# A change to a kernel

A Trainium2 kernel in raw Bass for eight cores. Each change is traced through the code before it is run; then its result is given, and at the end why.

## The inputs

From the reference program:

~~~python
D_MODEL = 1024
BATCH = 8
SEQ = 8192
DEPTH = 1
DEC_BATCH = 16
DEC_SEQ = 32
PAST_LEN = 1024
CHUNK = 64
EPS = 1e-6
D_INNER = 2 * D_MODEL
M_HEAD_DIM = 64
M_HEADS = D_INNER // M_HEAD_DIM
M_GROUPS = 4
M_HPG = M_HEADS // M_GROUPS
D_STATE = 128
CONV_W = 4
CONV_DIM = D_INNER + 2 * M_GROUPS * D_STATE
A_HEADS = 16
A_KV = 4
A_REP = A_HEADS // A_KV
A_HEAD_DIM = 64
A_WIDTH = A_HEADS * A_HEAD_DIM
WINDOW = 128
BAND = WINDOW // CHUNK
ROT_DIM = A_HEAD_DIM // 4
ROPE_THETA = 500000.0
ATTN_ROWS = min(WINDOW, PAST_LEN)
D_FF = 2816
IN_SIZES = (D_INNER, CONV_DIM, M_HEADS, A_WIDTH, A_KV * A_HEAD_DIM, A_KV * A_HEAD_DIM, D_MODEL, D_MODEL)
D_IN_PROJ = sum(IN_SIZES)
IN_SPLITS = tuple(int(s) for s in np.cumsum(IN_SIZES)[:-1])
def setup_inputs(seed: int = 0) -> dict:
    key = jax.random.key(seed)
    ks = iter(jax.random.split(key, 32))
    f32 = jnp.float32
    def nrm(shape, scale):
        return jax.random.normal(next(ks), shape, f32) * scale
    def gain(shape):
        return 1.0 + nrm(shape, 0.02)
    dt_u = jax.random.uniform(next(ks), (DEPTH, M_HEADS), f32)
    dt0 = jnp.exp(dt_u * (math.log(0.1) - math.log(0.001)) + math.log(0.001))
    dt_bias = dt0 + jnp.log(-jnp.expm1(-dt0))
    a_log = jnp.log(jax.random.uniform(next(ks), (DEPTH, M_HEADS), f32, minval=1.0, maxval=16.0))
    return {
        'x_prompt': nrm((BATCH, SEQ, D_MODEL), 1.0),
        'x_sample': nrm((DEC_BATCH, DEC_SEQ, D_MODEL), 1.0),
        'state_conv': nrm((DEPTH, DEC_BATCH, CONV_W - 1, CONV_DIM), 1.0),
        'state_ssm': nrm((DEPTH, DEC_BATCH, M_HEADS, M_HEAD_DIM, D_STATE), 0.1),
        'cache_k': nrm((DEPTH, DEC_BATCH, ATTN_ROWS, A_KV, A_HEAD_DIM), 1.0),
        'cache_v': nrm((DEPTH, DEC_BATCH, ATTN_ROWS, A_KV, A_HEAD_DIM), 1.0),
        'ffn1_pre_g': gain((DEPTH, D_MODEL)),
        'ffn1_w_gu': nrm((DEPTH, D_MODEL, 2 * D_FF), D_MODEL ** -0.5),
        'ffn1_w_down': nrm((DEPTH, D_FF, D_MODEL), D_FF ** -0.5),
        'ffn1_post_g': gain((DEPTH, D_MODEL)),
        'mix_pre_g': gain((DEPTH, D_MODEL)),
        'w_in': nrm((DEPTH, D_MODEL, D_IN_PROJ), D_MODEL ** -0.5),
        'conv_w': nrm((DEPTH, CONV_W, CONV_DIM), CONV_W ** -0.5),
        'conv_b': nrm((DEPTH, CONV_DIM), 0.02),
        'dt_bias': dt_bias,
        'a_log': a_log,
        'd_skip': gain((DEPTH, M_HEADS)),
        'm_norm_g': gain((DEPTH, D_INNER)),
        'attn_sink': nrm((DEPTH, A_HEADS), 1.0),
        'w_br_m': nrm((DEPTH, D_INNER, D_MODEL), D_INNER ** -0.5),
        'w_br_a': nrm((DEPTH, A_WIDTH, D_MODEL), A_WIDTH ** -0.5),
        'w_o': nrm((DEPTH, D_MODEL, D_MODEL), D_MODEL ** -0.5),
        'mix_post_g': gain((DEPTH, D_MODEL)),
        'ffn2_pre_g': gain((DEPTH, D_MODEL)),
        'ffn2_w_gu': nrm((DEPTH, D_MODEL, 2 * D_FF), D_MODEL ** -0.5),
        'ffn2_w_down': nrm((DEPTH, D_FF, D_MODEL), D_FF ** -0.5),
        'ffn2_post_g': gain((DEPTH, D_MODEL)),
    }
~~~

## The kernel

This version passes the check below. Parts that the changes do not touch are left out, as marked.

~~~python
import contextlib
import math
import numpy as np
import ml_dtypes
import concourse.bass as bass
import concourse.mybir as mybir
from concourse.bass_utils import run_bass_kernel_spmd
F32 = mybir.dt.float32
BF16 = mybir.dt.bfloat16
AF = mybir.ActivationFunctionType
ALU = mybir.AluOpType
AX = mybir.AxisListType
P = 128
D = 1024
DFF = 2816
DI = 2048
CONV = 3072
NH = 32
HP = 64
NS = 128
NG = 4
KC = 8
FC = 22
DINP = 8736
EPS = 1e-6
PAST_LEN = 1024
ROT = 16
THETA = 500000.0
OFF_Z, OFF_XBC, OFF_DT, OFF_Q, OFF_K, OFF_V, OFF_GM, OFF_GA = 0, 2048, 5120, 5152, 6176, 6432, 6688, 7712
ENGS = ("pe", "act", "dve", "pool", "sp")
class Buf:
    __slots__ = ("name", "last_w", "readers", "excl")
    def __init__(self, name="", pending=None):
        self.name = name
        self.excl = False
        self.last_w = None
        self.readers = list(pending) if pending else []
# ... lines 38 to 41 left out
class DmaKey:
    def __init__(self, sem, grouped=False):
        self.sem = sem
        self.n = 0
        self.grouped = grouped
PE_GHZ = 2.4
SEM_NS = 70.0
DMA_BPNS = 300.0
CAST_BPNS = 95.0
TABLE_NS = 1400.0
NONPE = {"mix": 0.5}
BOOST = {"ffn": 0.0}
HEAD = {"ringA": 0.3, "ringB": 0.3, "xio": 0.3, "cast": 100.0, "mix": 0.05}
WINDOW = {"cast": 100000, "ringA": 100, "ringB": 100, "xio": 100, "mix": 600, "ffn": 600}
TABS = {
# ... lines 57 to 59 left out
def hpush(h, x):
    h.append(x)
    i = len(h) - 1
    while i > 0:
        p = (i - 1) >> 1
        if h[p] <= x:
            break
        h[i] = h[p]
        i = p
    h[i] = x
# ... lines 70 to 87 left out
def free_elems(ap):
    n = 1
    for d in ap.shape[1:]:
        n *= d
    return n
class Rec:
    def __init__(self, nc):
        self.nc = nc
        self.ops = []
        self.lane = "mix"
        self.cyc = 0
        self.streams = {e: [] for e in ENGS}
        self.sems = {e: nc.alloc_semaphore("sem_" + e) for e in ENGS}
        self.final_keys = []
    def key(self, name, grouped=False):
        self.nk = getattr(self, "nk", 0) + 1
        return DmaKey(self.nc.alloc_semaphore("dk%d_%s" % (self.nk, name)), grouped)
    def op(self, eng, method, reads, writes, *args, key=None, **kwargs):
        o = Op()
        o.eng = eng
        o.fn = (method, args, kwargs)
        o.key = key
        o.is_dma = key is not None
        o.sig = False
        o.count = None
        o.seq = len(self.ops)
        o.lane = self.lane
        o.cyc = self.cyc
        o.users = []
        o.vc = None
        if key is not None:
            key.n += 1
            o.ord = key.n
        deps = {}
        ex = [b for b in reads if b.excl]
        if ex:
            writes = list(writes) + [b for b in ex if b not in writes]
        def add(d, kind):
            if d is o:
                return
            w = d.is_dma or not (d.eng == eng and not o.is_dma and eng == "pe")
            c = deps.get(d.seq)
            if c is None or (w and not c[1]):
                deps[d.seq] = (d, w)
        for b in reads:
            if b.last_w is not None:
                add(b.last_w, "raw")
        for b in writes:
            if b.last_w is not None:
                add(b.last_w, "waw")
            for r in b.readers:
                add(r, "war")
        o.deps = list(deps.values())
        for b in reads:
            b.readers.append(o)
        for b in writes:
            b.last_w = o
            b.readers = []
        self.cost(o)
        self.ops.append(o)
        return o
    def cost(self, o):
        m, a, kw = o.fn
# ... lines 151 to 189 left out
    def pending(bufs):
        out = {}
        for b in bufs:
            for d in ([b.last_w] if b.last_w is not None else []) + b.readers:
                out[d.seq] = d
        return list(out.values())
# ... lines 196 to 226 left out
        def push(o):
            if pos[o.seq] >= oldest[o.lane] + WINDOW[o.lane]:
                hpush(parked[o.lane], (pos[o.seq], o.seq))
            else:
                hpush(future[o.eng], (o.ready, o.seq))
# ... lines 232 to 432 left out
    def __init__(self, ap, nb=1, name=""):
        self.ap = ap
        self.span = None
        self.b = [Buf(name) for _ in range(nb)]
    def renew(self, pending):
        self.b = [Buf("", pending) for _ in self.b]
def prod(xs):
    r = 1
    for x in xs:
        r *= x
    return r
# ... lines 444 to 449 left out
DN_GROUPS = ((0, 8), (8, 8), (16, 6))
NPS_MIX = 4
NXB = 4
PRO = 9
VW = 72
def build(n_prompt, NB, n_samp=2, samp_len=32, stages="all"):
    nc = bass.Bass("TRN2", target_bir_lowering=False)
    R = Rec(nc)
    TMAX = 128 * NB
    nt = n_prompt // TMAX
    assert nt * TMAX == n_prompt
    NPOSX = n_prompt + n_samp * samp_len
    def din(name, shape, dt=F32):
        return nc.dram_tensor(name, list(shape), dt, kind="ExternalInput").ap()
    def dout(name, shape, dt=F32):
        return nc.dram_tensor(name, list(shape), dt, kind="ExternalOutput").ap()
# ... lines 466 to 477 left out
    NPAR = PAR["_n"]
    params_d = din("params", [P, NPAR])
    NCB = CB["_n"]
# ... lines 481 to 493 left out
    def out_key(name):
        k = R.key(name)
        R.final_keys.append(k)
        return k
    def sb(name, shape, dt=F32):
        return nc.alloc_sbuf_tensor(name, list(shape), dt)
    def tt(name, shape, dt=F32, nb=1):
        t = sb(name, shape, dt)
        return TT(t[:], nb, name)
    class Arena:
        def __init__(self, name, nbytes):
            self.t = sb(name, [P, nbytes // 2], BF16)
            self.nbytes = nbytes
            self.off = 0
            self.hi = 0
        def carve(self, shape, dt, nb=1, name=""):
            nel = prod(shape[1:])
            esz = 2 if dt == BF16 else 4
            nbytes = (nel * esz + 31) // 32 * 32
            assert self.off + nbytes <= self.nbytes, (name, self.off, nbytes, self.nbytes)
            a = self.t[:, self.off // 2:(self.off + nel * esz) // 2]
            self.off += nbytes
            self.hi = max(self.hi, self.off)
            if dt == F32:
                a = a.bitcast(F32)
            if len(shape) == 3:
                a = a.rearrange("p (a b) -> p a b", b=shape[2])
            elif len(shape) == 4:
                a = a.rearrange("p (a b c) -> p a b c", b=shape[2], c=shape[3])
            t_ = TT(a, nb, name)
            t_.span = (self.off - nbytes, self.off)
            return t_
    par = tt("par_sb", [P, NPAR])
    cbf = tt("cbf_sb", [P, NCB], BF16)
# ... lines 528 to 530 left out
    def pv(name):
        o, n = PAR[name]
        return par.ap[:, o:o + n]
    def cv_(name):
        o, n = CB[name]
        return cbf.ap[:, o:o + n]
    ident = cv_("ident")
# ... lines 538 to 548 left out
    dskip = pv("dskip")
    negcol = pv("negcol")
# ... lines 551 to 557 left out
    class PsPool:
        def __init__(self):
            self.banks = []
            for i in range(8):
                t = nc.alloc_psum_tensor("ps%d" % i, [P, 512], F32)
                tb = TT(t[:], 1, "ps%d" % i)
                tb.bf = t[:].bitcast(BF16)
                tb.b[0].excl = True
                tb.home = "mix" if i < NPS_MIX else "ffn"
                self.banks.append(tb)
            self.free = {h: [x for x in self.banks if x.home == h] for h in ("mix", "ffn")}
        def next(self):
            return self.free[R.lane].pop(0)
        def rel(self, *bs):
            for b in bs:
                self.free[b.home].append(b)
    psum = PsPool()
    @contextlib.contextmanager
    def lane(name):
        was = R.lane
        R.lane = name
        yield
        R.lane = was
    SLOT = 4096
    units = {}
    unit_defs = {}
    NCK = 12
# ... lines 585 to 588 left out
    def def_unit(name, n, srcs, grp):
        unit_defs[name] = (n, srcs, grp)
        unit_order.append(name)
    def make_unit(name):
        n, srcs, grp = unit_defs[name]
        d = nc.dram_tensor("wb_" + name, [P, n], BF16, kind="Internal").ap()
        bs = []
        for dv, src in srcs:
            b = Buf(name)
            ci = cast_i[0] % NCK
            cast_i[0] += 1
            with lane("cast"):
                R.op("pool", "dma_start", [], [b, cast_dummy[ci]], out=dv(d), in_=src, key=cast_keys[ci])
            bs.append(b)
        units[name] = (d, bs, n)
    def get_unit(name):
        return units[name]
    def kcview(w, c0, ncols):
        return w.rearrange("(kc p) n -> p kc n", p=P)[:, :, c0:c0 + ncols]
    def v3(k):
        return lambda d: d.rearrange("p (k n) -> p k n", k=k)
# ... lines 610 to 642 left out
    def prepass(seq):
        for name in seq:
            if name not in units:
                make_unit(name)
    def ffn_unit_seq(f):
        s_ = []
        for u in range(11):
            s_.append("gu%d_%d" % (f, u))
        for half in range(2):
            for gi in range(3):
                s_.append("dn%d_%d_%d" % (f, half, gi))
        return s_
# ... lines 655 to 674 left out
    def make_resident(name, slot):
        n, srcs, grp = unit_defs[name]
        d = nc.dram_tensor("wb_" + name, [P, n], BF16, kind="Internal").ap()
        for dv, src in srcs:
            ci = cast_i[0] % NCK
            cast_i[0] += 1
            with lane("cast"):
                R.op("pool", "dma_start", [], slot.b + [cast_dummy[ci]], out=dv(slot.ap[:, 0:n]), in_=src, key=cast_keys[ci])
        res[name] = slot
        units[name] = (d, [Buf(name)], n)
    def keep_resident(name):
        d, bs, n = units[name]
        with lane("xio"):
            R.op("sp", "dma_start", res[name].b, bs, out=d, in_=res[name].ap[:, 0:n], key=R.key("keep%d" % len(kept)))
        kept.append(name)
    kept = []
    class WStream:
        def __init__(self, name, nslot):
            self.seq = []
            self.lane = "ring" + name
            self.issued = 0
            self.cons = 0
            self.nslot = nslot
            self.look = nslot - 1
            self.ring = [tt("wslot%s%d" % (name, i), [P, SLOT], BF16) for i in range(nslot)]
            self.keys = [R.key("ring%s%d" % (name, i)) for i in range(nslot)]
        def _issue(self):
            i = self.issued
            d, bs, n = get_unit(self.seq[i])
            slot = self.ring[i % self.nslot]
            with lane(self.lane):
                R.op("sp", "dma_start", bs, slot.b, out=slot.ap[:, 0:n], in_=d, key=self.keys[i % self.nslot])
            self.issued += 1
        def acquire(self, name, hold=0):
            i = self.cons
            assert self.seq[i] == name, (self.seq[i], name)
            while self.issued < min(len(self.seq), i + 1 + self.look - hold):
                self._issue()
            self.cons += 1
            return self.ring[i % self.nslot]
# ... lines 715 to 756 left out
        for bi, k in enumerate(tl.blocks):
# ... lines 758 to 762 left out
        tl.nb = len(tl.blocks)
    wsA = WStream("A", 3)
    wsB = WStream("B", 2)
    NBX = max(NB, n_samp)
    NPRO = min(PRO, nt)
    mx = Arena("mx", MX_BYTES[NB])
    static = []
    def cv_tt(name, shape, dt=F32, nb=1):
        t = mx.carve(shape, dt, nb, name)
        static.append(t)
        return t
# ... lines 774 to 781 left out
        def __init__(self, nm, width, mk):
            self.junk = mk("junk" + nm, [P, width], BF16)
            self.etmp = tt("etmp" + nm, [P, 512], F32)
            self.stat = [tt("stat%s%d" % (nm, i), [P, 8], F32) for i in range(4)]
            self.i = 0
        def new_stat(self):
            s_ = self.stat[self.i % 4]
            self.i += 1
            return s_
    scrA = Scr("A", 2048, cv_tt)
    scrB = Scr("B", 1024, tt)
    x1_d = nc.dram_tensor("x1_d", [NPRO * TMAX, D], F32, kind="Internal").ap()
    x1_keys = [R.key("x1s%d" % i) for i in range(NXB)]
    x1_done = {}
    def load_x(ti):
        tl = tiles[ti]
        xb = x_bufs[ti % NXB]
        src = tl.src
        rd = []
        if ti in x1_done:
            src, rd = x1_done[ti]
        with lane("xio"):
            R.op("sp", "dma_start", rd, xb.b, out=xb.ap[0:tl.n, 0:tl.nb, :], in_=src, key=x_keys[ti % NXB])
    def spill_x(ti):
        xb = x_bufs[ti % NXB]
        dst = x1_d[ti * TMAX:(ti + 1) * TMAX, :].rearrange("(b p) d -> p b d", p=128)
        b = Buf("x1")
        with lane("xio"):
            R.op("sp", "dma_start", xb.b, [b], out=dst, in_=xb.ap, key=x1_keys[ti % NXB])
        x1_done[ti] = (dst, [b])
    def store_x(ti):
        tl = tiles[ti]
        xb = x_bufs[ti % NXB]
        with lane("xio"):
            R.op("sp", "dma_start", xb.b, [], out=tl.dst, in_=xb.ap[0:tl.n, 0:tl.nb, :], key=xst_keys[ti % NXB])
    pro = [False]
    def rstd_from(ssq_ap, n, st, col, dim, extra, eps=EPS):
        e2 = float(extra) ** 2
        c = st.ap[0:n, col:col + 1]
        if pro[0]:
            R.op("dve", "tensor_scalar", st.b, st.b, out=c, in0=ssq_ap, scalar1=1.0 / (dim * e2), scalar2=eps / e2, op0=ALU.mult, op1=ALU.add)
            R.op("act", "activation", st.b, st.b, out=c, in_=c, func=AF.Sqrt)
            R.op("dve", "reciprocal", st.b, st.b, out=c, in_=c)
            return
        R.op("pool", "tensor_scalar", st.b, st.b, out=c, in0=ssq_ap, scalar1=1.0 / (dim * e2), scalar2=eps / e2, op0=ALU.mult, op1=ALU.add)
        R.op("pool", "tensor_tensor", st.b + dconst.b, st.b, out=c, in0=c, in1=dconst.ap[0:n, 48:49], op=ALU.pow)
    def norm_T(tl, xb, g_ap, dst, scr):
        for k in tl.blocks:
# ... lines 830 to 844 left out
            psum.rel(ps)
    def post_norm_add(xb, k, accs, g_ap, scale, scr, eps=EPS):
        n = k.n
        st = scr.new_stat()
# ... lines 849 to 860 left out
    def ffn_w(name):
        return res[name] if pro[0] else wsB.acquire(name)
    def ffn_norm(tl, xb, f):
        norm_T(tl, xb, gpre[f], xnT, scrB)
    def ffn_up(tl, xb, f):
        T = tl.T
        for u in range(11):
            slot = ffn_w("gu%d_%d" % (f, u))
            wv = slot.ap.rearrange("p (kc gu jj c) -> p kc gu jj c", kc=KC, gu=2, jj=2)
            for jj in range(2):
# ... lines 871 to 877 left out
                s = sg[j % 2]
                R.op("act", "activation", gps.b, s.b, out=s.ap[:, 0:T], in_=gps.ap[:, 0:T], func=AF.Tanh, scale=0.5)
                R.op("dve", "scalar_tensor_tensor", gps.b + s.b, s.b, out=s.ap[:, 0:T], in0=s.ap[:, 0:T], scalar=1.0, in1=gps.ap[:, 0:T],
                     op0=ALU.add, op1=ALU.mult)
                R.op("dve", "scalar_tensor_tensor", ups.b + s.b, [hT.b[j]], out=hT.ap[:, j, 0:T], in0=s.ap[:, 0:T], scalar=0.5, in1=ups.ap[:, 0:T],
                     op0=ALU.mult, op1=ALU.mult)
                psum.rel(gps, ups)
    def ffn_down(tl, xb, f):
        accs = [[psum.next() for _ in tl.blocks] for _ in range(2)]
        for half in range(2):
            for gi, (k0, nk) in enumerate(DN_GROUPS):
                slot = ffn_w("dn%d_%d_%d" % (f, half, gi))
                wv = slot.ap[:, 0:nk * 512].rearrange("p (k n) -> p k n", k=nk)
                for kk in range(nk):
                    kc = k0 + kk
                    for k in tl.blocks:
                        R.op("pe", "matmul", slot.b + [hT.b[kc]], accs[half][k.bi].b, accs[half][k.bi].ap[0:k.n, :],
                             lhsT=hT.ap[:, kc, k.col0:k.col0 + k.n], rhs=wv[:, kk, :], start=(kc == 0), stop=(kc == FC - 1))
        for k in tl.blocks:
            a2 = [accs[0][k.bi], accs[1][k.bi]]
            post_norm_add(xb, k, a2, gpost[f], 0.5, scrB)
            psum.rel(*a2)
    do_mix = stages in ("all", "mix")
    if do_mix:
        for si, s in enumerate([prompt] + samp):
            s.halo = tt("halo%d" % si, [P, 3, 24], F32)
        hbufs = [(cv_tt("hTa", [P, DI], F32, nb=4), cv_tt("hTa_bf", [P, DI], BF16, nb=4))]
        prompt.h, prompt.hbf = hbufs[0]
        for i, s in enumerate(samp):
            s.h, s.hbf = hbufs[0]
        kT_all = cv_tt("kT_all", [P, 2, (NB + 1) * 128], BF16, nb=NB + 1)
        v_all = cv_tt("v_all", [P, NB + 1, 4, VW], BF16, nb=NB + 1)
        YG = cv_tt("yg", [P, DI], F32, nb=4)
        CS = cv_tt("cs_sb", [P, 2, TMAX], F32)
        ymT = mx.carve([P, 16, TMAX], BF16, nb=NBX, name="ymT")
        PREW = max(3 + TMAX, n_samp * (3 + samp_len))
        pre = [mx.carve([P, PREW], F32, name="pre") for _ in range(2)]
        acc = [mx.carve([P, TMAX], F32, name="acc") for _ in range(2)]
        xc = [mx.carve([P, TMAX], BF16, name="xc") for _ in range(2)]
        xh_tok = mx.carve([P, NBX, DI], BF16, nb=NBX, name="xh_tok")
        B_tok = mx.carve([P, NBX, 512], BF16, nb=NBX, name="B_tok")
        BT = mx.carve([P, 4, TMAX], BF16, name="BT")
        CT = mx.carve([P, 4, TMAX], BF16, name="CT")
        dtw = mx.carve([P, NBX, 32], F32, nb=NBX, name="dtw")
        dtA = mx.carve([P, NBX, 32], BF16, nb=NBX, name="dtA")
        base = mx.off
        zs = mx.carve([P, NBX, DI], BF16, nb=NBX, name="zs")
        xdt = mx.carve([P, 1024], BF16, nb=2, name="xdt")
        xdtw = mx.carve([P, 1024], BF16, nb=2, name="xdtw")
        rhs1 = [mx.carve([P, 8, 128], BF16, name="rhs1") for _ in range(2)]
        xd = mx.carve([P, 1024], BF16, nb=2, name="xd")
        Eb = [mx.carve([P, 8, 128], BF16, name="E") for _ in range(2)]
        Gm = [mx.carve([P, 8, 128], BF16, name="G") for _ in range(2)]
        cbm = mx.carve([P, 4, 128], BF16, name="cbm")
        t1 = [mx.carve([P, 512], F32, name="t1") for _ in range(1)] * 2
        t2 = [mx.carve([P, 512], F32, name="t2") for _ in range(2)]
        eacs = mx.carve([P, 64], F32, name="eacs")
        SSDB = [zs, xdt, xdtw] + rhs1 + [xd] + Eb + Gm + [cbm, t1[0]] + t2 + [eacs]
        yg = YG
        yn = scrA.junk
        hstage_ap = yg.ap.rearrange("p (c n) -> p c n", n=128)
        kvout0 = scrA.etmp.ap[:, 0:256], scrA.etmp.b
        kvout1 = scrA.etmp.ap[:, 256:512], scrA.etmp.b
        cs = CS
        mx.off = base
        gates = [mx.carve([P, 8, TMAX], BF16, nb=8, name="gate%d" % i) for i in range(2)]
        qT = mx.carve([P, 8, TMAX], BF16, nb=8, name="qT")
        attnT = mx.carve([P, 8, TMAX], BF16, nb=NBX, name="attnT")
        rt1 = [mx.carve([P, TMAX], F32, name="rt1") for _ in range(2)]
        rt2 = [mx.carve([P, TMAX], F32, name="rt2") for _ in range(2)]
        qb = [mx.carve([P, TMAX], BF16, name="qb") for _ in range(2)]
        den = [mx.carve([P, 8], F32, name="den") for _ in range(2)]
        mid_ = mx.off
        mixf = mx.carve([P, 8, TMAX], F32, nb=8, name="mixf")
        mx.off = mid_
        PT = [mx.carve([P, 4, 128], BF16, name="PT") for _ in range(4)]
        attn_tok = [mx.carve([P, 1024], BF16, name="attn_tok") for _ in range(2)]
        mx.off = base
        krot_f = mx.carve([P, 4, 128], F32, name="krot_f")
        bt = rt1
        mixedT = qT
        ATTB = [krot_f, qT, attnT] + rt1 + rt2 + qb + den + PT + attn_tok
        arena_all = SSDB + ATTB + gates + [mixf]
        static += [ymT] + pre + acc + xc + [xh_tok, B_tok, BT, CT, dtw, dtA]
        cs_key = R.key("cs")
        misc_keys = {}
        def misc_out(name, reads, **kw):
            k = out_key("o_" + name)
            R.op("sp", "dma_start", reads, [], key=k, **kw)
        def enter(to):
            was = [(t_.span, t_.b) for t_ in arena_all]
            for t_ in to:
                lo, hi = t_.span
                t_.renew(Rec.pending([b for (l, h), bs in was if l < hi and lo < h for b in bs]))
        def bc3(ap2, a, b_):
            return ap2.unsqueeze(2).to_broadcast([ap2.shape[0], a, b_])
        def bcm(ap2, a, b_):
            return ap2.unsqueeze(1).to_broadcast([ap2.shape[0], a, b_])
        def lkey(nm):
            return R.key(nm)
        def load_halo(k):
            s = k.seq
            stg = scrA.etmp
            R.op("sp", "dma_start", [], stg.b, out=stg.ap[0:72, 0:128], in_=st_conv[k.sidx].rearrange("r (c p) -> (r c) p", p=P), key=lkey("lh%d" % k.sidx))
            ps = psum.next()
            R.op("pe", "transpose", stg.b + par.b, ps.b, ps.ap[:, 0:72], stg.ap[0:72, 0:128], identf[0:72, 0:72])
            R.op("act", "activation", ps.b, s.halo.b, out=s.halo.ap.rearrange("p r c -> p (r c)"), in_=ps.ap[:, 0:72], func=AF.Copy)
            psum.rel(ps)
        def load_seq_state_ssm(k):
            s = k.seq
            b = k.sidx
            R.op("sp", "dma_start", [], yg.b, out=hstage_ap, in_=st_ssm[b].rearrange("(c p) n -> p c n", p=P), key=lkey("ls%d" % b))
            for c4 in range(4):
                ps = psum.next()
                pv4 = ps.ap.rearrange("p (a b) -> p a b", b=128)
                for cc in range(4):
                    c = c4 * 4 + cc
                    R.op("pe", "transpose", [yg.b[c4]] + par.b, ps.b, pv4[:, cc, :], hstage_ap[:, c, :], identf)
                R.op("act", "activation", ps.b, [s.h.b[c4]], out=s.h.ap[:, c4 * 512:(c4 + 1) * 512], in_=ps.ap, func=AF.Copy)
                R.op("dve", "tensor_scalar", ps.b, [s.hbf.b[c4]], out=s.hbf.ap[:, c4 * 512:(c4 + 1) * 512], in0=ps.ap, scalar1=1.0, scalar2=None, op0=ALU.mult)
# ... lines 998 to 1038 left out
        def m1_xbc(tl):
            T = tl.T
# ... lines 1041 to 1045 left out
            def views(c):
                pr = pre[c % 2]
                prv = pr.ap[:, 0:nruns * W3].rearrange("p (r w) -> p r w", w=W3)
                ac = acc[c % 2]
                acv = ac.ap[:, 0:T].rearrange("p (r w) -> p r w", w=ln)
                if c < 16:
                    dap, dbufs = xc[c % 2].ap[:, 0:T], xc[c % 2].b
                elif c < 20:
                    dap, dbufs = BT.ap[:, c - 16, 0:T], BT.b
                else:
                    dap, dbufs = CT.ap[:, c - 20, 0:T], CT.b
                return pr, prv, ac, acv, dap, dbufs
# ... lines 1058 to 1076 left out
            def s2(c):
                pr, prv, ac, acv, dap, dbufs = views(c)
                for j in range(3):
                    R.op("dve", "scalar_tensor_tensor", pr.b + par.b + ac.b, ac.b, out=acv, in0=prv[:, :, j:j + ln],
                         scalar=convw[:, c * 4 + j:c * 4 + j + 1], in1=acv, op0=ALU.mult, op1=ALU.add)
                R.op("act", "activation", ac.b + par.b, dbufs, out=dap, in_=ac.ap[:, 0:T], func=AF.Silu)
# ... lines 1083 to 1105 left out
        def m2_dtv_z(tl):
# ... lines 1107 to 1120 left out
            for u in range(4):
                slot = wsA.acquire("z%d" % u)
                wv = slot.ap.rearrange("p (k n) -> p k n", k=KC)
                for k in tl.blocks:
                    ps = psum.next()
                    for kc in range(KC):
                        R.op("pe", "matmul", slot.b + [uT.b[k.bi]], ps.b, ps.ap[0:n, :], lhsT=uT.ap[:, kc, k.col0:k.col0 + n], rhs=wv[:, kc, :],
                             start=(kc == 0), stop=(kc == KC - 1))
                    R.op("act", "activation", ps.b, [zs.b[k.bi]], out=zs.ap[0:n, k.bi, u * 512:(u + 1) * 512], in_=ps.ap[0:n, :], func=AF.Silu)
                    psum.rel(ps)
        def m3_ssd(tl, k, mid=None):
            L = k.n
# ... lines 1133 to 1135 left out
            dA = dtA.ap[0:L, bi, :]
            v3_ = lambda ap: ap.rearrange("p (h c) -> p h c", c=64)
            ps_s = psum.next()
            R.op("pe", "matmul", [dtA.b[bi]] + cbf.b, ps_s.b, ps_s.ap[0:L, 0:32], lhsT=tri[0:L, 0:L], rhs=dA, start=True, stop=True)
            R.op("pe", "matmul", [dtA.b[bi]] + cbf.b, ps_s.b, ps_s.ap[:, 32:64], lhsT=ones[0:L, :], rhs=dA, start=True, stop=True)
            R.op("act", "activation", ps_s.b, eacs.b, out=eacs.ap[0:L, 0:32], in_=ps_s.ap[0:L, 0:32], func=AF.Exp)
            R.op("act", "activation", ps_s.b, eacs.b, out=eacs.ap[:, 32:64], in_=ps_s.ap[:, 32:64], func=AF.Exp)
            psum.rel(ps_s)
            decay = eacs.ap[:, 32:64]
            ps_cb = psum.next()
            pcb = ps_cb.ap.rearrange("p (g l) -> p g l", l=128)
            for g in range(4):
                R.op("pe", "matmul", BT.b + CT.b, ps_cb.b, pcb[0:L, g, 0:L], lhsT=BT.ap[:, g, c0:c0 + L], rhs=CT.ap[:, g, c0:c0 + L], start=True, stop=True)
            R.op("dve", "tensor_tensor", ps_cb.b + cbf.b, cbm.b, out=cbm.ap[0:L, :, 0:L], in0=pcb[0:L, :, 0:L], in1=bcm(tri[0:L, 0:L], 4, L), op=ALU.mult)
            psum.rel(ps_cb)
            def stA(g):
                r1 = rhs1[g % 2]
                E = Eb[g % 2]
                gs = slice(g * 512, (g + 1) * 512)
                g2 = slice((g % 2) * 512, (g % 2 + 1) * 512)
                R.op("pool", "tensor_tensor", [dtA.b[bi]] + cbf.b, r1.b, out=r1.ap[0:L, :, 0:L], in0=bc3(dA[:, 8 * g:8 * g + 8], 8, L),
                     in1=bcm(tri[0:L, 0:L], 8, L), op=ALU.mult)
                R.op("pool", "tensor_tensor", [xh_tok.b[bi], dtw.b[bi]], [xdt.b[g % 2]], out=v3_(xdt.ap[0:L, g2]),
                     in0=v3_(xh_tok.ap[0:L, bi, gs]), in1=bc3(dtw.ap[0:L, bi, 8 * g:8 * g + 8], 8, 64), op=ALU.mult)
                R.op("dve", "tensor_tensor", [xh_tok.b[bi]] + par.b, [xd.b[g % 2]], out=v3_(xd.ap[0:L, g2]),
                     in0=v3_(xh_tok.ap[0:L, bi, gs]), in1=bc3(dskip[0:L, 8 * g:8 * g + 8], 8, 64), op=ALU.mult)
                for hh in range(2):
                    ps = psum.next()
                    pv_ = ps.ap.rearrange("p (h l) -> p h l", l=128)[0:L, :, 0:L]
                    if L == 128:
                        R.op("pe", "matmul", r1.b + cbf.b, ps.b, ps.ap[:, :], lhsT=trs[0:L, 0:L], rhs=r1.ap[0:L, 4 * hh:4 * hh + 4, :].rearrange("p h l -> p (h l)"),
                             start=True, stop=True)
                    else:
                        for h4 in range(4):
                            R.op("pe", "matmul", r1.b + cbf.b, ps.b, pv_[:, h4, :], lhsT=trs[0:L, 0:L], rhs=r1.ap[0:L, 4 * hh + h4, 0:L], start=True, stop=True)
                    R.op("act", "activation", ps.b, E.b, out=E.ap[0:L, 4 * hh:4 * hh + 4, 0:L], in_=pv_, func=AF.Exp)
                    psum.rel(ps)
                R.op("pool", "tensor_tensor", [xdt.b[g % 2]] + E.b, [xdtw.b[g % 2]], out=v3_(xdtw.ap[0:L, g2]), in0=v3_(xdt.ap[0:L, g2]),
                     in1=E.ap[0:L, :, L - 1:L].to_broadcast([L, 8, 64]), op=ALU.mult)
            def stB(g):
                E = Eb[g % 2]
                G_ = Gm[g % 2]
                R.op("dve", "tensor_tensor", E.b + cbm.b, G_.b, out=G_.ap[0:L, :, 0:L], in0=E.ap[0:L, :, 0:L], in1=bcm(cbm.ap[0:L, g, 0:L], 8, L), op=ALU.mult)
                y_ps = psum.next()
                R.op("pe", "matmul", [xd.b[g % 2]] + cbf.b, y_ps.b, y_ps.ap[0:L, :], lhsT=ident[0:L, 0:L], rhs=xd.ap[0:L, (g % 2) * 512:(g % 2 + 1) * 512], start=True, stop=False)
                for h in range(8):
                    hh_ = 8 * g + h
                    R.op("pe", "matmul", G_.b + [xdt.b[g % 2]], y_ps.b, y_ps.ap[0:L, h * 64:(h + 1) * 64], lhsT=G_.ap[0:L, h, 0:L], rhs=xdt.ap[0:L, (hh_ % 16) * 64:(hh_ % 16 + 1) * 64],
                         start=False, stop=(h == 7))
                yi_ps = psum.next()
                R.op("pe", "matmul", CT.b + [s.hbf.b[g]], yi_ps.b, yi_ps.ap[0:L, :], lhsT=CT.ap[:, g, c0:c0 + L], rhs=s.hbf.ap[:, g * 512:(g + 1) * 512],
                     start=True, stop=True)
                a1 = t1[0]
                a2 = t2[g % 2]
                R.op("dve", "tensor_tensor", yi_ps.b + eacs.b, a1.b, out=v3_(a1.ap[0:L, :]), in0=v3_(yi_ps.ap[0:L, :]), in1=bc3(eacs.ap[0:L, 8 * g:8 * g + 8], 8, 64),
                     op=ALU.mult)
                R.op("dve", "tensor_tensor", y_ps.b + a1.b, a2.b, out=a2.ap[0:L, :], in0=y_ps.ap[0:L, :], in1=a1.ap[0:L, :], op=ALU.add)
                psum.rel(y_ps, yi_ps)
                R.op("pool", "tensor_tensor", a2.b + [zs.b[bi]], [yg.b[g]], out=yg.ap[0:L, g * 512:(g + 1) * 512], in0=a2.ap[0:L, :],
                     in1=zs.ap[0:L, bi, g * 512:(g + 1) * 512], op=ALU.mult)
            def stC(g):
                S_ps = psum.next()
                R.op("pe", "matmul", [B_tok.b[bi], xdtw.b[g % 2]], S_ps.b, S_ps.ap[:, :], lhsT=B_tok.ap[0:L, bi, g * 128:(g + 1) * 128],
                     rhs=xdtw.ap[0:L, (g % 2) * 512:(g % 2 + 1) * 512], start=True, stop=True)
                hsl = s.h.ap[:, g * 512:(g + 1) * 512]
                R.op("pool", "tensor_tensor", [s.h.b[g]] + eacs.b, [s.h.b[g]], out=v3_(hsl), in0=v3_(hsl), in1=bc3(decay[:, 8 * g:8 * g + 8], 8, 64), op=ALU.mult)
                R.op("dve", "tensor_tensor", [s.h.b[g]] + S_ps.b, [s.h.b[g]], out=hsl, in0=S_ps.ap[:, :], in1=hsl, op=ALU.add)
                psum.rel(S_ps)
                R.op("act", "activation", [s.h.b[g]], [s.hbf.b[g]], out=s.hbf.ap[:, g * 512:(g + 1) * 512], in_=hsl, func=AF.Copy)
            stA(0)
            if mid is not None:
                mid()
            for g in range(4):
# ... lines 1209 to 1212 left out
        def m3_norm(tl, k):
            L = k.n
            c0 = k.col0
            bi = k.bi
            st = scrA.new_stat()
            R.op("act", "activation", yg.b, scrA.junk.b + st.b, out=scrA.junk.ap[0:L, 0:DI], in_=yg.ap[0:L, :], func=AF.Square, accum_out=st.ap[0:L, 0:1])
            rstd_from(st.ap[0:L, 0:1], L, st, 1, DI, 1.0)
            R.op("act", "activation", yg.b + st.b, yn.b, out=yn.ap[0:L, :], in_=yg.ap[0:L, :], func=AF.Copy, scale=st.ap[0:L, 1:2])
            for i in range(2):
                ps = psum.next()
                ptv = ps.bf.rearrange("p (a b) -> p a b", b=128)
                for cc in range(8):
                    c = 8 * i + cc
                    R.op("pe", "transpose", yn.b + cbf.b, ps.b, ptv[:, cc, 0:L], yn.ap[0:L, c * 128:(c + 1) * 128], ident[0:L, 0:L])
                R.op("dve", "tensor_tensor", ps.b + par.b, [ymT.b[bi]], out=ymT.ap[:, 8 * i:8 * i + 8, c0:c0 + L], in0=ptv[:, :, 0:L],
                     in1=bc3(gmn[:, 8 * i:8 * i + 8], 8, L), op=ALU.mult)
                psum.rel(ps)
        def rope(ps, T, i, dst_ap, dst_bufs, kout_j=None):
            q_b = qb[i % 2]
            a1 = rt1[i % 2]
            a2 = rt2[i % 2]
            R.op("act", "activation", ps.b, q_b.b, out=q_b.ap[:, 0:T], in_=ps.ap[:, 0:T], func=AF.Copy)
            sw = psum.next()
            R.op("pe", "matmul", q_b.b + cbf.b, sw.b, sw.ap[:, 0:T], lhsT=rm, rhs=q_b.ap[:, 0:T], start=True, stop=True)
            R.op("dve", "tensor_tensor", ps.b + cs.b, a1.b, out=a1.ap[:, 0:T], in0=ps.ap[:, 0:T], in1=cs.ap[:, 0, 0:T], op=ALU.mult)
            R.op("dve", "tensor_tensor", sw.b + cs.b, a2.b, out=a2.ap[:, 0:T], in0=sw.ap[:, 0:T], in1=cs.ap[:, 1, 0:T], op=ALU.mult)
            psum.rel(sw)
            return a1, a2
        def m4_qkv(tl):
            T = tl.T
# ... lines 1243 to 1287 left out
            if tl.blocks[-1].last:
# ... lines 1289 to 1291 left out
                for m in range(2):
                    R.op("pe", "transpose", krot_f.b + par.b, ps.b, pv4[0:wd, m, :], krot_f.ap[:, m, 0:wd], identf)
                ko, kob = kvout1
                R.op("act", "activation", ps.b, kob, out=ko[0:wd, :], in_=ps.ap[0:wd, 0:256], func=AF.Copy)
                psum.rel(ps)
                misc_out("k", kob, out=(k_s if tl.is_samp else k_p), in_=ko[0:wd, :])
        def m4_attn(tl, k):
# ... lines 1299 to 1305 left out
            else:
                if not k.first:
                    keysets.append((kT_all.ap[:, :, bi * 128:(bi + 1) * 128], [kT_all.b[bi]], v_all.ap[:, bi, :, :], [v_all.b[bi]], 128, None, 0))
                ownb = (1, None)
# ... lines 1310 to 1312 left out
            def scores(j):
                m, rp = divmod(j, 2)
                sbk = [psum.next(), psum.next()]
                svs = [b_.ap.rearrange("p (s q) -> p s q", q=128) for b_ in sbk]
                ptb = [PT[2 * (j % 2)], PT[2 * (j % 2) + 1]]
                for ks, ke in enumerate(keysets):
                    kap, kbufs, nk = ke[0], ke[1], ke[4]
                    for hl in range(4):
                        hf = hl % 2
                        hp = hl // 2
                        ch = 4 * m + 2 * rp + hp
                        R.op("pe", "matmul", kbufs + [qT.b[ch]], sbk[hf].b, svs[hf][0:nk, ks * 2 + hp, 0:n], lhsT=kap[hf * 64:(hf + 1) * 64, m, 0:nk],
                             rhs=qT.ap[hf * 64:(hf + 1) * 64, ch, c0:c0 + n], start=True, stop=True)
                for hf in range(2):
                    pt = ptb[hf]
                    for ks, ke in enumerate(keysets):
                        nk, b0, b1 = ke[4], ke[5], ke[6]
                        sl = slice(2 * ks, 2 * ks + 2)
                        if b0 is None and b1 is None:
                            R.op("act", "activation", sbk[hf].b, pt.b, out=pt.ap[0:nk, sl, 0:n], in_=svs[hf][0:nk, sl, 0:n], func=AF.Exp, scale=0.125)
                        else:
                            for q0, bcol in ((0, b0), (64, b1)):
                                kw = {} if bcol is None else {"bias": negcol[0:nk, bcol:bcol + 1]}
                                R.op("act", "activation", sbk[hf].b + par.b, pt.b, out=pt.ap[0:nk, sl, q0:q0 + 64], in_=svs[hf][0:nk, sl, q0:q0 + 64],
                                     func=AF.Exp, scale=0.125, **kw)
                psum.rel(*sbk)
                return ptb
            def pv_out(j, ptb):
                m, rp = divmod(j, 2)
                o_ps = psum.next()
                ov = o_ps.ap[:, 0:260].rearrange("p (f r c) -> p f r c", r=2, c=65)
                for hf in range(2):
                    for hp in range(2):
                        for ks, ke in enumerate(keysets):
                            vap, vbufs, nk = ke[2], ke[3], ke[4]
                            R.op("pe", "matmul", ptb[hf].b + vbufs, o_ps.b, ov[0:n, hf, hp, :], lhsT=ptb[hf].ap[0:nk, ks * 2 + hp, 0:n], rhs=vap[0:nk, 2 * m + hf, 0:65],
                                 start=(ks == 0), stop=(ks == nks - 1))
                dn = den[j % 2]
                dv_ = dn.ap.rearrange("p (w f r) -> p w f r", f=2, r=2)
                es = esink.rearrange("p (m f q r) -> p m f q r", m=2, f=2, q=2)[0:n, m, :, rp, :]
                R.op("dve", "tensor_tensor", o_ps.b + dconst.b, dn.b, out=dv_[0:n, 0], in0=ov[0:n, :, :, 64], in1=es, op=ALU.add)
                R.op("dve", "reciprocal", dn.b, dn.b, out=dn.ap[0:n, 4:8], in_=dn.ap[0:n, 0:4])
                ao = at.ap.rearrange("p (m f q r c) -> p m f q r c", m=2, f=2, q=2, r=2)[0:n, m, :, rp, :, :]
                R.op("dve", "tensor_tensor", o_ps.b + dn.b, at.b, out=ao, in0=ov[0:n, :, :, 0:64],
                     in1=dv_[0:n, 1].unsqueeze(3).to_broadcast([n, 2, 2, 64]), op=ALU.mult)
                psum.rel(o_ps)
            pts = scores(0)
# ... lines 1360 to 1365 left out
            for c in range(8):
                R.op("pe", "transpose", at.b + cbf.b, ps.b, ptv[:, c, 0:n], at.ap[0:n, c * 128:(c + 1) * 128], ident[0:n, 0:n])
            R.op("act", "activation", ps.b, [attnT.b[bi]], out=attnT.ap[:, :, c0:c0 + n], in_=ptv[:, :, 0:n], func=AF.Copy)
            psum.rel(ps)
        def m4_save_prev(tl):
            if tl.is_samp:
                return
            R.op("act", "activation", [kT_all.b[NB]], [kT_all.b[0]], out=kT_all.ap[:, :, 0:128], in_=kT_all.ap[:, :, NB * 128:(NB + 1) * 128], func=AF.Copy)
            R.op("pool", "tensor_copy", [v_all.b[NB]], [v_all.b[0]], out=v_all.ap[:, 0, :, :], in_=v_all.ap[:, NB, :, :])
        def m5_gates(tl):
            T = tl.T
# ... lines 1377 to 1389 left out
        def m5_merge(tl, xb):
            T = tl.T
# ... lines 1392 to 1430 left out
        def front(tl, xb):
            norm_T(tl, xb, gpre["m"], uT, scrA)
            for k in tl.blocks:
                if k.is_samp:
                    load_halo(k)
            yield
            for _ in m1_xbc(tl):
                yield
# ... lines 1439 to 1458 left out
        def back(tl):
            enter(ATTB)
            m4_qkv(tl)
            for k in tl.blocks:
                if k.is_samp:
                    load_seq_state_kv(k)
                m4_attn(tl, k)
            m4_save_prev(tl)
            enter(gates + [mixf])
            m5_gates(tl)
    NT = len(tiles)
    FRONT = ["xbc%d" % u for u in range(6)]
    MERGE = ["brm0", "brm1", "brm2", "brm3", "bra0", "bra1", "wo0", "wo1"]
    MIDDLE = ["dt", "z0", "z1", "z2", "z3", "q0", "q1", "kv", "gm0", "ga0", "gm1", "ga1"]
# ... lines 1473 to 1491 left out
    def run_norm(i):
        if i < len(ffns) and i not in normed:
            normed.add(i)
            t, f = ffns[i]
            ffn_norm(tiles[t], x_bufs[t % NXB], f)
    mixed = [-1]
    def run_ffn(t, f):
        i = fi[0]
        assert ffns[i] == (t, f)
        with lane("ffn"):
            run_norm(i)
            xb = x_bufs[t % NXB]
            ffn_up(tiles[t], xb, f)
            if i + 1 < len(ffns) and (ffns[i + 1][1] == 0 or mixed[0] >= ffns[i + 1][0]):
                run_norm(i + 1)
            ffn_down(tiles[t], xb, f)
        fi[0] += 1
    def run(*gens):
        live = list(gens)
        while live:
            for g in list(live):
                if next(g, True):
                    live.remove(g)
# ... lines 1515 to 1526 left out
    prepass(mix_unit_seq() + ffn_unit_seq(1))
    pro[0] = True
    R.cyc = -NPRO
    load_x(0)
# ... lines 1531 to 1533 left out
        R.cyc = t - NPRO
# ... lines 1535 to 1541 left out
    for name in ffn_unit_seq(0):
        if name not in kept:
            keep_resident(name)
    pro[0] = False
    R.cyc = -1
    over = [(r_.span, r_.b) for r_ in res.values() if r_.span]
    for t_ in static + arena_all:
        lo, hi = t_.span
        t_.renew(Rec.pending([b for (l, h), bs in over if l < hi and lo < h for b in bs]))
    R.op("pool", "memset", [], prompt.halo.b, prompt.halo.ap, 0.0)
    R.op("pool", "memset", [], prompt.h.b, prompt.h.ap, 0.0)
    R.op("pool", "memset", [], prompt.hbf.b, prompt.hbf.ap, 0.0)
    R.op("pool", "memset", [], v_all.b, v_all.ap, 1.0)
    load_x(0)
    load_x(1)
    run(front(tiles[0], x_bufs[0]))
    for t in range(NT):
        R.cyc = t
        if t + 2 < NT:
            load_x(t + 2)
        if NPRO <= t + 1 < NT:
            run_ffn(t + 1, 0)
        if t > 0:
# ... lines 1565 to 1572 left out
            run(fr, mg)
        else:
            run(mg)
        mixed[0] = t
    R.cyc = NT
    run_ffn(NT - 1, 1)
    store_x(NT - 1)
    R.emit()
    return nc
MX_BYTES = {2: 62208 + 33984, 4: 150 * 1024}
def _layout(entries):
    d = {}
    o = 0
    for name, n in entries:
        d[name] = (o, n)
        o += n
    d["_n"] = o
    return d
PAR = _layout([("gpre1", 8), ("gpre2", 8), ("gmix", 8), ("gmn", 16), ("convw", 96), ("convb", 24),
               ("gpost1", 1024), ("gpost2", 1024), ("gpostm", 1024), ("dtb", 32), ("alog", 32), ("dskip", 32),
               ("sink", 16), ("identf", 128), ("negcol", 2)])
CB = _layout([("ident", 128), ("tri", 128), ("trs", 128), ("ones", 128), ("rm", 128)])
def pack_params(inp):
    a = np.zeros((P, PAR["_n"]), np.float32)
    def put(name, v):
        o, n = PAR[name]
        a[:, o:o + n] = v
    def chunked(v):
        return np.asarray(v, np.float32).reshape(-1, P).T
    def bc(v):
        return np.broadcast_to(np.asarray(v, np.float32).reshape(1, -1), (P, np.asarray(v).size))
# ... lines 1604 to 1614 left out
    put("alog", bc(inp["a_log"][0]))
    put("dskip", bc(inp["d_skip"][0]))
    put("sink", bc(inp["attn_sink"][0]))
    put("identf", np.eye(P, dtype=np.float32))
# ... lines 1619 to 1625 left out
    def put(name, v):
        o, n = CB[name]
        a[:, o:o + n] = v.reshape(P, n)
# ... lines 1629 to 1655 left out
N_CORES = 8
NB_DEFAULT = 2
# ... lines 1658 to 1661 left out
    cbf = pack_consts()
# ... lines 1663 to 1675 left out
        sl = slice(2 * c, 2 * c + 2)
# ... lines 1677 to 1697 left out
def kernel(**inputs):
    n_prompt = int(np.asarray(inputs["x_prompt"]).shape[1])
    n_cores = int(np.asarray(inputs["x_prompt"]).shape[0])
    nc = build(n_prompt, NB_DEFAULT)
    maps = make_in_maps(inputs, n_prompt, n_cores)
    res = run_bass_kernel_spmd(nc, maps, core_ids=list(range(n_cores)))
    return gather(res.results, n_prompt, n_cores)
~~~

## The check

Each version is built for the chip and then run in the instruction-level simulator with its race detector on. The run must end, and the outputs must be finite and agree with the reference within bounds. A version can fail by a data race, a semaphore race, a deadlock, NaN or inf, wrong values, a read of memory that it has not written, or a refusal by the build. The simulator fills memory that was never written with NaN and refuses most reads of bytes that still belong to an earlier tile.

## Change 1, to the kernel above

~~~diff
--- before.py
+++ after.py
@@ -908,6 +908,7 @@
         kT_all = cv_tt("kT_all", [P, 2, (NB + 1) * 128], BF16, nb=NB + 1)
         v_all = cv_tt("v_all", [P, NB + 1, 4, VW], BF16, nb=NB + 1)
         YG = cv_tt("yg", [P, DI], F32, nb=4)
+        DID = cv_tt("did", [P, 32, 128], BF16)
         CS = cv_tt("cs_sb", [P, 2, TMAX], F32)
         ymT = mx.carve([P, 16, TMAX], BF16, nb=NBX, name="ymT")
         PREW = max(3 + TMAX, n_samp * (3 + samp_len))
@@ -925,14 +926,12 @@
         xdt = mx.carve([P, 1024], BF16, nb=2, name="xdt")
         xdtw = mx.carve([P, 1024], BF16, nb=2, name="xdtw")
         rhs1 = [mx.carve([P, 8, 128], BF16, name="rhs1") for _ in range(2)]
-        xd = mx.carve([P, 1024], BF16, nb=2, name="xd")
         Eb = [mx.carve([P, 8, 128], BF16, name="E") for _ in range(2)]
         Gm = [mx.carve([P, 8, 128], BF16, name="G") for _ in range(2)]
         cbm = mx.carve([P, 4, 128], BF16, name="cbm")
         t1 = [mx.carve([P, 512], F32, name="t1") for _ in range(1)] * 2
-        t2 = [mx.carve([P, 512], F32, name="t2") for _ in range(2)]
         eacs = mx.carve([P, 64], F32, name="eacs")
-        SSDB = [zs, xdt, xdtw] + rhs1 + [xd] + Eb + Gm + [cbm, t1[0]] + t2 + [eacs]
+        SSDB = [zs, xdt, xdtw] + rhs1 + Eb + Gm + [cbm, t1[0]] + [eacs]
         yg = YG
         yn = scrA.junk
         hstage_ap = yg.ap.rearrange("p (c n) -> p c n", n=128)
@@ -944,8 +943,6 @@
         qT = mx.carve([P, 8, TMAX], BF16, nb=8, name="qT")
         attnT = mx.carve([P, 8, TMAX], BF16, nb=NBX, name="attnT")
         rt1 = [mx.carve([P, TMAX], F32, name="rt1") for _ in range(2)]
-        rt2 = [mx.carve([P, TMAX], F32, name="rt2") for _ in range(2)]
-        qb = [mx.carve([P, TMAX], BF16, name="qb") for _ in range(2)]
         den = [mx.carve([P, 8], F32, name="den") for _ in range(2)]
         mid_ = mx.off
         mixf = mx.carve([P, 8, TMAX], F32, nb=8, name="mixf")
@@ -954,6 +951,8 @@
         attn_tok = [mx.carve([P, 1024], BF16, name="attn_tok") for _ in range(2)]
         mx.off = base
         krot_f = mx.carve([P, 4, 128], F32, name="krot_f")
+        rt2 = [mx.carve([P, TMAX], F32, name="rt2") for _ in range(2)]
+        qb = [mx.carve([P, TMAX], BF16, name="qb") for _ in range(2)]
         bt = rt1
         mixedT = qT
         ATTB = [krot_f, qT, attnT] + rt1 + rt2 + qb + den + PT + attn_tok
@@ -1157,8 +1156,6 @@
                      in1=bcm(tri[0:L, 0:L], 8, L), op=ALU.mult)
                 R.op("pool", "tensor_tensor", [xh_tok.b[bi], dtw.b[bi]], [xdt.b[g % 2]], out=v3_(xdt.ap[0:L, g2]),
                      in0=v3_(xh_tok.ap[0:L, bi, gs]), in1=bc3(dtw.ap[0:L, bi, 8 * g:8 * g + 8], 8, 64), op=ALU.mult)
-                R.op("dve", "tensor_tensor", [xh_tok.b[bi]] + par.b, [xd.b[g % 2]], out=v3_(xd.ap[0:L, g2]),
-                     in0=v3_(xh_tok.ap[0:L, bi, gs]), in1=bc3(dskip[0:L, 8 * g:8 * g + 8], 8, 64), op=ALU.mult)
                 for hh in range(2):
                     ps = psum.next()
                     pv_ = ps.ap.rearrange("p (h l) -> p h l", l=128)[0:L, :, 0:L]
@@ -1177,7 +1174,10 @@
                 G_ = Gm[g % 2]
                 R.op("dve", "tensor_tensor", E.b + cbm.b, G_.b, out=G_.ap[0:L, :, 0:L], in0=E.ap[0:L, :, 0:L], in1=bcm(cbm.ap[0:L, g, 0:L], 8, L), op=ALU.mult)
                 y_ps = psum.next()
-                R.op("pe", "matmul", [xd.b[g % 2]] + cbf.b, y_ps.b, y_ps.ap[0:L, :], lhsT=ident[0:L, 0:L], rhs=xd.ap[0:L, (g % 2) * 512:(g % 2 + 1) * 512], start=True, stop=False)
+                for h in range(8):
+                    hh_ = 8 * g + h
+                    R.op("pe", "matmul", DID.b + [xh_tok.b[bi]], y_ps.b, y_ps.ap[0:L, h * 64:(h + 1) * 64], lhsT=DID.ap[0:L, hh_, 0:L],
+                         rhs=xh_tok.ap[0:L, bi, hh_ * 64:(hh_ + 1) * 64], start=(h == 0), stop=False)
                 for h in range(8):
                     hh_ = 8 * g + h
                     R.op("pe", "matmul", G_.b + [xdt.b[g % 2]], y_ps.b, y_ps.ap[0:L, h * 64:(h + 1) * 64], lhsT=G_.ap[0:L, h, 0:L], rhs=xdt.ap[0:L, (hh_ % 16) * 64:(hh_ % 16 + 1) * 64],
@@ -1186,13 +1186,12 @@
                 R.op("pe", "matmul", CT.b + [s.hbf.b[g]], yi_ps.b, yi_ps.ap[0:L, :], lhsT=CT.ap[:, g, c0:c0 + L], rhs=s.hbf.ap[:, g * 512:(g + 1) * 512],
                      start=True, stop=True)
                 a1 = t1[0]
-                a2 = t2[g % 2]
                 R.op("dve", "tensor_tensor", yi_ps.b + eacs.b, a1.b, out=v3_(a1.ap[0:L, :]), in0=v3_(yi_ps.ap[0:L, :]), in1=bc3(eacs.ap[0:L, 8 * g:8 * g + 8], 8, 64),
                      op=ALU.mult)
-                R.op("dve", "tensor_tensor", y_ps.b + a1.b, a2.b, out=a2.ap[0:L, :], in0=y_ps.ap[0:L, :], in1=a1.ap[0:L, :], op=ALU.add)
+                ysl = yg.ap[0:L, g * 512:(g + 1) * 512]
+                R.op("dve", "tensor_tensor", y_ps.b + a1.b, [yg.b[g]], out=ysl, in0=y_ps.ap[0:L, :], in1=a1.ap[0:L, :], op=ALU.add)
                 psum.rel(y_ps, yi_ps)
-                R.op("pool", "tensor_tensor", a2.b + [zs.b[bi]], [yg.b[g]], out=yg.ap[0:L, g * 512:(g + 1) * 512], in0=a2.ap[0:L, :],
-                     in1=zs.ap[0:L, bi, g * 512:(g + 1) * 512], op=ALU.mult)
+                R.op("pool", "tensor_tensor", [yg.b[g], zs.b[bi]], [yg.b[g]], out=ysl, in0=ysl, in1=zs.ap[0:L, bi, g * 512:(g + 1) * 512], op=ALU.mult)
             def stC(g):
                 S_ps = psum.next()
                 R.op("pe", "matmul", [B_tok.b[bi], xdtw.b[g % 2]], S_ps.b, S_ps.ap[:, :], lhsT=B_tok.ap[0:L, bi, g * 128:(g + 1) * 128],
@@ -1328,13 +1327,11 @@
                     for ks, ke in enumerate(keysets):
                         nk, b0, b1 = ke[4], ke[5], ke[6]
                         sl = slice(2 * ks, 2 * ks + 2)
-                        if b0 is None and b1 is None:
-                            R.op("act", "activation", sbk[hf].b, pt.b, out=pt.ap[0:nk, sl, 0:n], in_=svs[hf][0:nk, sl, 0:n], func=AF.Exp, scale=0.125)
-                        else:
-                            for q0, bcol in ((0, b0), (64, b1)):
-                                kw = {} if bcol is None else {"bias": negcol[0:nk, bcol:bcol + 1]}
-                                R.op("act", "activation", sbk[hf].b + par.b, pt.b, out=pt.ap[0:nk, sl, q0:q0 + 64], in_=svs[hf][0:nk, sl, q0:q0 + 64],
-                                     func=AF.Exp, scale=0.125, **kw)
+                        R.op("act", "activation", sbk[hf].b, pt.b, out=pt.ap[0:nk, sl, 0:n], in_=svs[hf][0:nk, sl, 0:n], func=AF.Exp, scale=0.125)
+                        if b0 is not None:
+                            R.op("pool", "memset", [], pt.b, pt.ap[64:128, sl, 0:64], 0.0)
+                        if b1 is not None:
+                            R.op("pool", "memset", [], pt.b, pt.ap[0:64, sl, 64:128], 0.0)
                 psum.rel(*sbk)
                 return ptb
             def pv_out(j, ptb):
@@ -1552,6 +1549,8 @@
     R.op("pool", "memset", [], prompt.h.b, prompt.h.ap, 0.0)
     R.op("pool", "memset", [], prompt.hbf.b, prompt.hbf.ap, 0.0)
     R.op("pool", "memset", [], v_all.b, v_all.ap, 1.0)
+    for h_ in range(32):
+        R.op("dve", "tensor_scalar", cbf.b + par.b, DID.b, out=DID.ap[:, h_, :], in0=ident, scalar1=dskip[:, h_:h_ + 1], scalar2=None, op0=ALU.mult)
     load_x(0)
     load_x(1)
     run(front(tiles[0], x_bufs[0]))
@@ -1579,7 +1578,7 @@
     store_x(NT - 1)
     R.emit()
     return nc
-MX_BYTES = {2: 62208 + 33984, 4: 150 * 1024}
+MX_BYTES = {2: 62208 + 33984 + 8192 - 6144, 4: 150 * 1024}
 def _layout(entries):
     d = {}
     o = 0
~~~

### Trace

**Step 1. The hunks.**
1. New static arena tile `DID` [128, 32, 128] bf16, carved before `CS`.
2. `xd` and `t2` leave the SSD region and `SSDB`.
3. `rt2` and `qb` leave their place after `rt1`.
4. `rt2` and `qb` are carved after `krot_f`, from `base`.
5. `stA` loses the DVE write of `xd`.
6. `stB`: one 512-column `start=True` matmul becomes eight 64-column matmuls into `y_ps`, with `start=(h == 0)`.
7. `stB`: DVE adds into `yg.b[g]`, Pool multiplies in place.
8. `scores`: unbiased Exp, then Pool memsets of `PT` corners.
9. 32 DVE writes fill `DID` after the prologue.
10. `MX_BYTES[2]` grows by 2048 bytes.

**Step 2. Does the arena fit?** NB=2, TMAX=256, NBX=2. The old size is 96192; the new is 98240.

Old SSD region, bytes per partition: zs 8192, xdt 2048, xdtw 2048, rhs1 4096, xd 2048, Eb 4096, Gm 4096, cbm 1024, t1 2048, t2 4096, eacs 256. The total is 34048, against 33984 in the constant, so the split needs checking.

Statics: junk 4096, hTa 8192, hTa_bf 4096, kT_all 1536, v_all 1728, yg 8192, cs 2048, ymT 8192, pre 2×1056 (259×4=1036, rounded up), acc 2048, xc 1024, xh_tok 8192, B_tok 2048, BT 2048, CT 2048, dtw 256, dtA 128. The total is 57984. `uT` (8×256×2 = 4096) would give 62080. Lines 774 to 781 are left out, so it is not shown where `uT` is carved. With 62080, base plus 34048 is 96128, within 96192, and the disagreement is a loose split.

New SSD region: 34048 − 6144 = 27904. New attention region: gates 8192, qT 4096, attnT 4096, rt1 2048, den 64, mixf 8192 = 26688; PT 4096 plus attn_tok 4096 matches mixf. The base grows by 8192 and the larger region shrinks by 6144, so the peak rises by exactly 2048. Whatever the old base was, the `carve` assert keeps its old margin. The SBUF total cannot be formed from the printed lines.

**Step 3. Do `rt2` and `qb` overlap a live tile?** From `base`: krot_f 0..2048, rt2 2048..4096, qb 4096..5120. `gates` spans 0..8192, and qT starts at 8192. In `ATTB` the three are disjoint from each other and from qT.

`enter(ATTB)` gives them the pending operations of `zs` (0..8192) and of the earlier gates by span. `enter(gates + [mixf])` then makes the gates inherit the readers and writers of krot_f, rt2 and qb. The printed users of rt2 and qb are in `rope`, which writes each before reading it. Its callers are left out, as are `m5_gates` and `m5_merge`; the printed alias `bt = rt1` stays outside the gates.

The shifted tiles (such as den, mixf, PT, Eb, Gm) are renewed by span as well. The call that enters `SSDB` is left out.

**Step 4. Who writes `DID` before it is read?** `cv_tt` appends it to `static`, so the loop `for t_ in static + arena_all: t_.renew(...)` hands it the pending users of any resident slot it overlaps. The fill comes after that loop, so its write waits on the prologue readers and the `keep_resident` DMAs. Where the resident slots are carved is left out.

h_=0 writes columns 0..127, h_=15 writes 1920..2047, h_=31 writes 3968..4095, on all 128 partitions. The whole tile is covered. In `add`, only PE-to-PE edges lose their wait, so the 32 DVE writes chain by write-after-write, and the PE read of `DID.b` waits on the last one.

The operands are bf16 `ident` in SBUF and an fp32 [128,1] pointer scalar, all from partition 0. `dskip` is broadcast to every partition by `bc`, so `DID[:, h, :]` is d_h times the identity.

**Step 5. Do the eight matmuls accumulate correctly?** `y_ps` is one bank of 512 fp32. The Trainium skill, page "PSUM — Partial Sum Buffer", states that a first matmul clears the written-bits of the whole bank on the quadrants it writes. A later matmul without the flag overwrites where the bit is clear and adds where it is set.

- h=0, `start=True`: clears the bank bits, writes columns 0..63.
- h=3, `start=False`: columns 192..255 have clear bits, so it overwrites and sets them.
- h=7: columns 448..511, likewise.
- Second loop: every column now has its bit set, so each G matmul adds.

This is the idiom that page names as working, with one first flag and disjoint columns. For L=128 four quadrants are cleared; for L=32 one, and all writes are to `[0:L]`. No other first matmul hits the bank, since `yi_ps = psum.next()` pops a different one before `psum.rel`. Matmuls complete in program order by the same page, and the shared `y_ps.b` keeps their issue order.

Indices: g=3, h=7 gives hh_=31, rhs columns 1984..2047 of 2048. Both operands are bf16. `xh_tok.b[bi]` is declared as a read, which replaces the edge that the removed DVE operation carried.

Precision: d_h is near 1 and is rounded to bf16, a relative error up to about 2^-8 on the skip term. The removed `xd` was itself rounded to bf16, so the error size is comparable.

**Step 6. Is the earlier write into `yg` safe?** The DVE add declares `[yg.b[g]]` as its write, so it waits on earlier readers: the `m3_norm` activations and the `hstage_ap` transposes. Pool then reads and writes the same slice after a cross-engine wait. In the record order the write sits in the same `stB(g)` where Pool wrote before, so staged state is overwritten no earlier in program order. DVE takes one PSUM input and one SBUF input. `a1` is rewritten at g+1 only after the add at g, a same-engine edge with a wait. `ysl` columns g×512 for g=0..3 cover 0..2047.

**Step 7. Do the memsets equal the mask?** PT holds keys on partitions and queries on the free axis. `ownb = (1, None)` gives b0=1: queries 0..63 were biased, and causality by chunks of 64 bars them from keys 64..127. The memset clears `[64:128, sl, 0:64]`, which matches. The previous block has b1=0: queries 64..127 must not see keys 0..63 under a band of two chunks, and `[0:64, sl, 64:128]` is cleared. The contents of `negcol` and the sample keysets are left out; the old branch indexed queries up to 128, so it served n=128 only.

Overflow: unit-scale q and k over 64 dimensions times 0.125 give scores of order one, far from the exp limit.

Order: Exp(ks=0), memset, Exp(ks=1), memset all write `pt.b`, so each waits on its predecessor, and the `pv_out` matmul waits on the last memset. Pool touches SBUF only, at start partitions 0 and 64. The denominator column is summed from the zeroed PT, so it agrees.

**Step 8. Weighing.** No printed line shows a race, an unwritten read or a wrong index. The riskiest new access is the `start=False` matmul at h=1..7 onto stale columns of `y_ps`; `start=(h == 0)` closes it by clearing the bank's bits. What remains open is the 2048-byte SBUF growth against an unseen total, and the unseen placement of resident slots. The forecast is a pass.

Verdict before the run: it passes the check (chance of passing: 72 in 100).

### Result

The version failed with a data race.

~~~text
RaceCondition: Serialization hazard (Pool instruction with Q7 core 4 writing SBUF partitions 64-79 then Pool instruction with Q7 core 0 writing SBUF partitions 64-79): the earlier instruction is Pool instruction #215 and engine Pool is only synchronized with Pool instructions through #214 when the current instruction issues; two Q7 cores both reading, or both writing, the same 16 SBUF partitions at the same time can corrupt data and hang the Pool engine (seen on trn2 hardware). Make the Pool engine wait for the earlier instruction's completion before it issues the current one.
Earlier instruction:
I-91851 :  PL TensorCopy wait:S[sem_act]>=415 out=[dt.bfloat16@mx_set+11008:[[49120, 128], [1, 288]]] in=[dt.bfloat16@mx_set+11584:[[49120, 128], [1, 288]]] 
Current instruction:
I-91852 :  PL Memset wait:S[sem_act]>=416 out=[dt.bfloat16@mx_set+3188064:[[49120, 64], [128, 2], [1, 64]]] mode=Const constant=0  update:S[sem_pool]++1
~~~

## Trying a fix

The earlier instruction is the Pool copy in `m4_save_prev`: 288 elements are 4 x `VW` of `v_all`, on 128 partitions, so core 4 writes 64-79. The current Memset's offset is 3188064 = 64 x 49120 + 44384: `pt.ap[64:128, sl, 0:64]`, added by the change. Q7 cores count from the operand's start partition, so there core 0 writes 64-79. The Memset declares only `pt.b`, which shares nothing with `v_all`; its printed wait, sem_act>=416, covers Pool only through #214, not #215. Either the wait or the shifted core mapping must go. A dependency on one copy would leave other full-height Pool work before and after the Memset exposed, so this clearing moves to DVE. The b1 memset starts at partition 0 and keeps each core on its own partitions; no other printed Pool operand starts higher.

~~~diff
--- before.py
+++ after.py
@@ -1330,5 +1330,5 @@
                         R.op("act", "activation", sbk[hf].b, pt.b, out=pt.ap[0:nk, sl, 0:n], in_=svs[hf][0:nk, sl, 0:n], func=AF.Exp, scale=0.125)
                         if b0 is not None:
-                            R.op("pool", "memset", [], pt.b, pt.ap[64:128, sl, 0:64], 0.0)
+                            R.op("dve", "tensor_scalar", pt.b, pt.b, out=pt.ap[64:128, sl, 0:64], in0=pt.ap[64:128, sl, 0:64], scalar1=0.0, scalar2=None, op0=ALU.mult)
                         if b1 is not None:
                             R.op("pool", "memset", [], pt.b, pt.ap[0:64, sl, 64:128], 0.0)
~~~

No printed Pool operand then starts above partition 0, so the cores keep one mapping. The DVE product reads corners that Exp has just written: `pt.b` orders it after Exp, and before the next Exp and the `pv_out` matmul. Scores of order one make each exponential finite, so zero times it is zero. No byte is added. What remains is the unseen `negcol` and keysets, and a later fault that the early stop hid, such as values outside the bounds. Chance of passing: 85 in 100.

The patched version passed the check.

The run confirms that moving the `[64:128]` clearing off Pool cures the reported hazard; the patched version was not run on a chip. The b1 memset stays on Pool and passed. The patch gives up one Pool memset, and its DVE product needs finite exponentials, which a memset would not. "Either the wait or the shifted core mapping must go" is wrong: the wait was missing and would have to be supplied. No other printed place needs mending.

## Why change 1 failed

The rule comes from the message: two Q7 cores both reading, or both writing, the same 16 partitions at once is a hazard unless Pool waits for the earlier instruction. It holds even where the bytes are disjoint. Before the change each printed Pool instruction started at partition 0, so each core kept to its own partitions and needed no such wait. The message reports corruption and hangs on trn2.

The trace in hindsight. Step 7 went wrong. It wrote "Pool touches SBUF only, at start partitions 0 and 64" and went no further on Pool. It followed only the edges on `pt.b`, and the memsets' neighbours on the Pool queue were never listed.

The printed code showed the warning signs. This memset is the only printed Pool instruction that starts at a nonzero partition, and `add` orders operations only through shared buffers. The trace did not consult the warning in the Trainium skill, page "GPSIMD Engine Reference", that consecutive Pool instructions do not order the Q7 cores.

Step 8's "No printed line shows a race" was therefore false, and the riskiest new access was this memset, not the `y_ps` matmul that it named. The sums in step 2 recount correctly: base 62080 + 8192 plus 18496 gives 88768 bytes, the memset's 44384 elements.

To carry over. When a change adds a Pool instruction whose input or output starts at a nonzero partition, list the Pool instructions that can still be running beside it, before or after. Work out which Q7 core serves which partitions in each, counting from the start partition. Where two different cores both read, or both write, the same 16 partitions, check that Pool waits for the earlier instruction's completion, even where the bytes are disjoint. A tracker that orders by shared buffers draws no such edge.
